# A change to a kernel

A Trainium2 kernel in raw Bass. Each change is traced through the code before it is run; then its result is given, and at the end why.

## The inputs

From the reference program:

~~~python
D_MODEL = 1024
BATCH = 1
SEQ = 128
DEPTH = 1
DEC_BATCH = 1
DEC_SEQ = 512
PAST_LEN = 128
GRID_W = 64
N_HEADS = 4
D_QK = 64
D_V = 128
ATTN_W = N_HEADS * D_V
CONV_W = D_MODEL - ATTN_W
CONV_K = 3
IN_W = 3 * ATTN_W + 3 * CONV_W
N_GROUPS = 4
EXP_PER_GROUP = 4
N_EXPERTS = N_GROUPS * EXP_PER_GROUP
TOP_K = 2
D_EXPERT = 512
ROPE_BASE = 10000.0
Q_BLOCK = 128
EPS = 1e-6
kernel_name = "hymba_diffattn_shortconv_hiermoe_dit_step"
_drawn_inputs = setup_inputs
def setup_inputs(seed: int = 0) -> dict:
    key = jax.random.key(seed)
    ks = jax.random.split(key, 26)
    def nrm(k, shape, s):
        return jax.random.normal(k, shape, jnp.float32) * s
    D = D_MODEL
    return {
        "x_prompt": nrm(ks[0], (BATCH, SEQ, D), 1.0),
        "x_sample": nrm(ks[1], (DEC_BATCH, DEC_SEQ, D), 1.0),
        "cache_k": nrm(ks[2], (DEC_BATCH, DEPTH, N_HEADS, PAST_LEN, 2 * D_QK), 1.0),
        "cache_v": nrm(ks[3], (DEC_BATCH, DEPTH, N_HEADS, PAST_LEN, D_V), 1.0),
        "c": nrm(ks[4], (DEC_BATCH, D), 1.0),
        "c_ctx": nrm(ks[5], (D,), 1.0),
        "w_mod": nrm(ks[6], (DEPTH, D, 6 * D), 0.5 * D ** -0.5),
        "b_mod": nrm(ks[7], (DEPTH, 6 * D), 0.02),
        "g_pre1": 1.0 + nrm(ks[8], (DEPTH, D), 0.02),
        "g_post1": 1.0 + nrm(ks[9], (DEPTH, D), 0.02),
        "g_pre2": 1.0 + nrm(ks[10], (DEPTH, D), 0.02),
        "g_post2": 1.0 + nrm(ks[11], (DEPTH, D), 0.02),
        "w_in": nrm(ks[12], (DEPTH, D, IN_W), D ** -0.5),
        "conv_w": nrm(ks[13], (DEPTH, CONV_K, CONV_W), CONV_K ** -0.5),
        "lambda_q1": nrm(ks[14], (DEPTH, D_QK), 0.1),
        "lambda_k1": nrm(ks[15], (DEPTH, D_QK), 0.1),
        "lambda_q2": nrm(ks[16], (DEPTH, D_QK), 0.1),
        "lambda_k2": nrm(ks[17], (DEPTH, D_QK), 0.1),
        "subln_g": 1.0 + nrm(ks[18], (DEPTH, D_V), 0.02),
        "w_o": nrm(ks[19], (DEPTH, D, D), D ** -0.5),
        "w_router_group": nrm(ks[20], (DEPTH, D, N_GROUPS), D ** -0.5),
        "w_router_expert": nrm(ks[21], (DEPTH, D, N_EXPERTS), D ** -0.5),
        "w_exp_gate": nrm(ks[22], (DEPTH, N_EXPERTS, D, D_EXPERT), D ** -0.5),
        "w_exp_up": nrm(ks[23], (DEPTH, N_EXPERTS, D, D_EXPERT), D ** -0.5),
        "w_exp_down": nrm(ks[24], (DEPTH, N_EXPERTS, D_EXPERT, D), D_EXPERT ** -0.5),
    }
def setup_inputs(seed=0):
    import zlib
    import numpy as np
    out = dict(_drawn_inputs(seed))
    spreads = {}
    factors = {'g_post2': 23.811, 'lambda_q1': 10.934}
    for name, (base, spread) in spreads.items():
        noise = np.random.default_rng([zlib.crc32(name.encode()), seed]).standard_normal(out[name].shape)
        drawn = base * np.exp(spread * noise) if base else spread * noise
        out[name] = __import__('jax').numpy.asarray(drawn.astype(out[name].dtype))
    for name, factor in factors.items():
        out[name] = (out[name] * factor).astype(out[name].dtype)
    return out
~~~

## The kernel

This version passes the check below. Parts that the changes do not touch are left out, as marked.

~~~python
import itertools
import math
from contextlib import ExitStack
import concourse.bass as bass
from concourse import mybir
F32 = mybir.dt.float32
F32R = mybir.dt.float32r
I32 = mybir.dt.int32
U32 = mybir.dt.uint32
ALU = mybir.AluOpType
ACT = mybir.ActivationFunctionType
AX = mybir.AxisListType.X
P = 128
# ... lines 14 to 16 left out
TB = (L_LAT + L_CTX) // P
CTX = TB - 1
# ... lines 19 to 36 left out
BLOCKS = (3, CTX, 0, 1, 2)
LOW, HIGH = 3 * P, 2 * P
EDGE = L_LAT + 2
def build(nc, a):
# ... lines 41 to 47 left out
    xs_d = nc.dram_tensor("expert_rows", [XS_TILES * P, D], F32).ap()
    os_d = xs_d
    ctx = ExitStack()
    with ctx:
        def sb(name, shape, dt=F32):
            return ctx.enter_context(nc.sbuf_tensor(name, shape, dt))
        def sem(name):
            return ctx.enter_context(nc.semaphore(name))
# ... lines 56 to 84 left out
        def col(i, n=1):
            return small[:, i:i + n]
        gpre1 = col(16, 8)
        convw = col(24, 12).rearrange("p (t c) -> p t c", t=3)
        subg = col(36)
        lamq = col(37, 2)
        A1 = col(40, 16).rearrange("p (c k) -> p c k", c=2)
        B1 = col(56, 16).rearrange("p (c k) -> p c k", c=2)
        ssq, rt, rstd = col(84, 5), col(89, 5), col(94, 5)
        lamp = col(99)
        nlam = col(100)
        epsc = col(101)
        lamw = col(102, 4)
        gate = col(106, 10).rearrange("p (j b) -> p j b", j=2)
        nm = col(116, 4).rearrange("p (u c) -> p u c", c=2)
        r2, tco = col(120, 2), col(122, 2)
        em, vv, fr = col(124, 4), col(128, 4), col(132, 4)
        rto = col(136, 4)
        ss2, rt2, rs2 = col(140, 5), col(145, 5), col(150, 5)
        ss3, rt3, rs3 = col(155, 5), col(160, 5), col(165, 5)
        ss4, rt4, rs4 = col(170, 5), col(175, 5), col(186, 5)
        sm = col(192, 40).rearrange("p (u c) -> p u c", c=2)
        oss = col(232, 20)
        logit = sb("logits", [P, TB, GROUPS + NEXP])
# ... lines 109 to 116 stand in the diff
            "mod_q mod_ev mod_sum mod_row col_mm a1_ready modst0 modst1 modout0 modout1 h_tr h_trc hT_lat hT_ctx "
            "z_mm roped v_done qk_tr qkT conv_mm conv_c conv_u conv_y cache_out "
            "s_mm neg_max exp0 exp1 p_ready p_tr pt_act pv_mm o_evac o_var o_root o_norm o_tr o_cat "
            "gate1_in scale2_in shift2_in gate2_in "
            "wo_mm wo_ev x2s rt2s rt3s h2s h2_tr h2T_ev lg_mm "
            "count_in first_oh first_half oh_ready cum_mm slots steer_ready zero_src zeroed scattered "
            "xs_in0 xs_in1 xs_tr xT_act g_mm u_mm sil act_a a_tr aT_ev dn_mm o_act os_out0 os_out1 "
            "ysq yrt yout y_dma dve_chain act_chain pool_chain").split()}
        def quarters(kind, c, lo=0, hi=4):
            return [(kind, c, r) for r in range(lo, hi)]
        def half(h):
            return quarters("mod", MOD_EARLY + h // 2, 2 * (h % 2), 2 * (h % 2) + 2)
        HALVES = {3: (0, 1), 4: (2,), 5: (3, 4), 6: (5,), 7: (6, 7), 8: (8,), 9: (9, 10), 10: (11,),
                  11: (12, 13), 12: (14,), 13: (15,)}
        SUM_AT = {4: 4, 5: 5, 7: 6, 8: 7, 9: 8, 11: 9, 12: 10, 14: 11}
        SPLITS = {2: quarters("in", 1, 0, 1), 3: quarters("in", 1, 1, 3), 4: quarters("in", 1, 3, 4)}
        for i in range(4):
            SPLITS[5 + i] = quarters("in", 2, i, i + 1)
            SPLITS[10 + i] = quarters("conv", 0, i, i + 1)
        STEP_SPLITS = {}
        for u, item, lo, hi in ((0, ("conv", 1), 0, 2), (1, ("conv", 1), 2, 4), (2, ("conv", 2), 0, 2), (3, ("conv", 2), 2, 3),
                                (4, ("conv", 2), 3, 4), (5, ("conv", 3), 0, 2), (6, ("conv", 3), 2, 3), (7, ("conv", 3), 3, 4),
# ... lines 139 to 149 left out
        at_ring = {item: q for q, item in enumerate(ring)}
        split_order = ([("in", c) for c in range(N_IN)] + [("conv", c) for c in range(4)] + [("o", c) for c in range(N_O)])
        place = {item: n for n, item in enumerate(split_order)}
# ... lines 153 to 196 left out
        def keys_of(u):
            return KEYS if BLOCKS[UNITS[u][1]] < CTX else L_CTX
# ... lines 199 to 209 left out
        gate2 = qkv[:, 4096:6144].rearrange("p (c d) -> p c d", c=2)
# ... lines 211 to 223 left out
                return raw[:, n - 4, :]
            o = (0, 1024, 6144, 7168)[n - 8]
            return qkv[:, o:o + 1024]
        def moe_sem(tile, j, r):
            n = pos(tile, j, r) % MOE_RAW
            return rawl[n - 4] if 4 <= n < 8 else rawl[RAW + (n if n < 4 else n - 4)]
        def moe_lo(tile, j, r):
            n = PRE_S + pos(tile, j, r) + 1
            return n if tile[0] is None else tile[0] * 24 + n
        def moe_loaded(tile, j, r):
            n = pos(tile, j, r)
            v = (raw_count[n % MOE_RAW - 4] if 4 <= n % MOE_RAW < 8 else 0) + 16 * (n // MOE_RAW + 1)
            return v if tile[0] is None else tile[0] * 32 + v
        xtile = [catT_mem[:, 0:1024], catT_mem[:, 1024:2048]]
        ostage = [catT_mem[:, 2048:3072], catT_mem[:, 3072:4096]]
        act_rows = qkv[:, 8192:8704]
        xS = hs[:, :, 0:1024].rearrange("p c (k t) -> p c k t", k=KC)
        aS = hs[:, :, 1024:1536].rearrange("p c (k t) -> p c k t", k=4)
        sil = work[:, 640:1152]
        last_oh = work[:, 1408:2048].rearrange("p (b s) -> p b s", b=TB)
        last_g = work[:, 1408:2048]
# ... lines 245 to 250 stand in the diff
        gathered = [sem(f"gathered{b}") for b in range(TB)]
        def qr(g):
            return work[:, 1024 + 512 * (g % 2):1536 + 512 * (g % 2)]
        rw = {}
        at = [0]
        def rwork(name, n):
            rw[name] = work[:, 1024 + at[0]:1024 + at[0] + n]
            at[0] += n
        for name, n in (("gm", 5), ("eq", 20), ("oh", 20), ("dg", 20), ("eg", 20), ("sg", 5), ("ps", 5), ("E", 80),
                        ("o1", 80), ("o2", 80), ("m1", 5), ("m2", 5), ("d2", 5), ("e2", 5), ("t80", 80), ("f", 5),
                        ("A", 96), ("R", 80), ("nt", 16), ("st", 16), ("b2", 16), ("r", 5), ("bA", 5), ("bB", 5),
                        ("tt", 16), ("cmp", 160), ("tile", 16), ("v", 5), ("np", 1), ("e1", 1), ("sl", 10), ("in", 10), ("io8", 16), ("e128", 16), ("c15", 16)):
            rwork(name, n)
        assert at[0] <= 1024
# ... lines 265 to 270 stand in the diff
        @block.sync
        def _(sp):
            for b in range(TB):
                src = a["x_sample"][0, b * P:(b + 1) * P, :] if b < CTX else a["x_prompt"][0, :, :]
                sp.dma_start(x[:, b, :], src).then_inc(x_in[b], 16)
            def early_panel(n):
                c = EARLY[n]
                for r in range(4):
                    j = 4 * n + r
                    if j >= 8:
                        sp.wait_ge(S["mod_q"], j - 7)
                    sp.dma_start(early_slot(j).rearrange("p (k n) -> p k n", k=2),
                                 w_mod[:, 2 * r:2 * r + 2, c * N:(c + 1) * N]).then_inc(early[j % 8], 16)
            def quarter_free(q):
                kind, c, r = ring[q]
                if kind == "mod":
                    sp.wait_ge(S["mod_q"], 4 * c + r + 1)
                else:
                    sp.wait_ge(S["lo"], 4 * place[kind, c] + r + 1)
            def ring_in(q):
                kind, c, r = ring[q]
                k = 2 * r
                if q >= RAW:
                    quarter_free(q - RAW)
                if kind == "conv":
                    for part in range(3):
                        o = 3 * N + part * N + c * P
                        sp.dma_start(raw[:, q % RAW, 0:6 * P].rearrange("p (k a n) -> p k a n", k=2, a=3)[:, :, part, :],
                                     w_in[:, k:k + 2, o:o + P]).then_inc(rawl[q % RAW], 16)
                else:
                    src = {"mod": w_mod, "in": w_in, "o": w_o}[kind]
                    sp.dma_start(raw[:, q % RAW, :].rearrange("p (k n) -> p k n", k=2),
                                 src[:, k:k + 2, c * N:(c + 1) * N]).then_inc(rawl[q % RAW], 16)
            early_panel(0)
            early_panel(1)
            for q in range(RAW):
                ring_in(q)
            early_panel(2)
            early_panel(3)
            for q in range(RAW, PRE_Q):
# ... lines 311 to 317 stand in the diff
            sp.wait_ge(S["modout1"], 16 * (N_MOD - MOD_EARLY) // 2)
            x_back(3)
            x_back(CTX)
            sp.wait_ge(S["conv_y"], 8)
            sp.wait_ge(S["zeroed"], 32 * XS_TILES)
            for c in range(2):
                row_in(gate1, 2, c, S["gate1_in"])
            sp.wait_ge(S["lo"], PRE_S)
            for c in range(2):
                row_in(scale2, 4, c, S["scale2_in"])
            for c in range(2):
                row_in(shift2, 3, c, S["shift2_in"])
            sp.wait_ge(S["pv_mm"], LAST + 1)
            sp.wait_ge(S["o_tr"], TB)
            for b in range(3):
                x_back(b)
            def expert_quarters(tile, j, src, e):
                for r in range(4):
                    out = moe_raw(tile, j, r)
                    n = pos(tile, j, r)
                    if tile[0] is None and n < MOE_RAW:
                        if n == 4:
                            sp.wait_ge(S["h2s"], TB)
                        elif n == 10:
                            sp.wait_ge(S["lg_mm"], TB)
                    else:
                        v = PRE_S + n - MOE_RAW + 1
                        sp.wait_ge(S["lo"], v if tile[0] is None else tile[0] * 24 + v)
                    rows = slice(2 * r, 2 * r + 2)
                    if src is w_ed:
# ... lines 348 to 350 left out
                    sp.dma_start(out, src[e, :, rows, :].rearrange("a p k n -> p (a k) n")
                                 ).then_inc(moe_sem(tile, j, r), 16)
            def rows_in(tile):
                p = tile[1] % 2
                sp.wait_ge(S["xs_tr"], lin(tile, 1, -1))
                at = lin(tile, P, 0)
                src = xs_d[at:at + P, :] if tile[0] is None else xs_d[bass.ds(at, P), :]
                sp.dma_start(xtile[p], src).then_inc(S[f"xs_in{p}"], 16)
            def expert_of(tile):
                if tile[0] is None:
                    return slice(tile[1], tile[1] + 1)
                e = sp.value_load(steer[0:1, bass.ds(lin(tile, 1, 0), 1)], min_val=0, max_val=NEXP - 1)
                return bass.ds(e, 1)
            def tile_in(tile):
                rows_in((tile[0], tile[1] + 1))
                e = expert_of(tile)
                expert_quarters(tile, 0, w_eg, e)
                expert_quarters(tile, 1, w_eu, e)
                expert_quarters(tile, 2, w_ed, expert_of((tile[0], tile[1] - 1)))
            expert_quarters((None, 0), 0, w_eg, slice(0, 1))
            expert_quarters((None, 0), 1, w_eu, slice(0, 1))
            expert_quarters((None, 1), 0, w_eg, slice(1, 2))
            expert_quarters((None, 1), 1, w_eu, slice(1, 2))
            sp.wait_ge(S["scattered"], 16 * 2 * TB)
            sp.wait_ge(S["xs_tr"], 1)
            sp.dma_start(xtile[1], xs_d[P:2 * P, :]).then_inc(S["xs_in1"], 16)
            sp.dma_start(xtile[0], xs_d[2 * P:3 * P, :]).then_inc(S["xs_in0"], 16)
            expert_quarters((None, 1), 2, w_ed, slice(0, 1))
            sp.wait_ge(S["steer_ready"], 1)
            later = sp.value_load(steer[0:1, 30:31], min_val=NEXP // 2 - 1, max_val=MAX_PAIRS - 1)
            with sp.Fori(0, later) as i:
                tile_in((i, 2))
                tile_in((i, 3))
            expert_quarters((later, 2), 0, w_ed, expert_of((later, 1)))
# ... lines 385 to 394 stand in the diff
            pool.memset(tri[:, :], 1.0).then_inc(S["pool_chain"], 1)
            pool.memset(bias_early, 0.0).then_inc(S["zero_pads"], 1)
            pool.memset(condz[:, :, :], 0.0).then_inc(S["zero_pads"], 1)
            pool.memset(ones[:, :], 1.0).then_inc(S["consts"], 1)
            pool.memset(epsc, EPS).then_inc(S["consts"], 1)
            pool.memset(col(181), 0.0).then_inc(S["os_out0"], 16)
            pool.memset(col(182), 0.0).then_inc(S["os_out1"], 16)
            pool.wait_ge(S["pool_chain"], 2)
            pool.affine_select(out=ident[:, :], in_=ident[:, :], compare_op=ALU.not_equal, fill=1.0, base=0,
                               pattern=[[-1, P]], channel_multiplier=1).then_inc(S["consts"], 1)
            pool.affine_select(out=tri[:, :], in_=tri[:, :], compare_op=ALU.is_gt, fill=0.0, base=0,
                               pattern=[[1, P]], channel_multiplier=-1).then_inc(S["consts"], 1)
            pool.iota(iota[:, 0:16], pattern=[[1, 16]], base=0, channel_multiplier=0,
                      allow_small_or_imprecise_dtypes=True).then_inc(S["consts"], 1)
            pool.wait_ge(S["a1_ready"], 2)
            with nc.allow_non_contiguous_dma(reason="tables by token and small rows"):
                for t in range(2):
                    pool.dma_start(rope[:, :, t, :], a["rope"][t, :, :].rearrange("(t p) d -> p t d", p=P)).then_inc(S["rope_in"], 16)
                pool.dma_start(ck, a["cache_k"].rearrange("b l h p d -> p (b l h) d")).then_inc(S["ck_in"], 16)
                pool.dma_start(V[:, 0, :].rearrange("p (h d) -> p h d", h=H), a["cache_v"].rearrange("b l h p d -> p (b l h) d")).then_inc(S["cv_in"], 16)
            def stage_mod(c):
                brow, grow, _ = mod_mem(c)
# ... lines 417 to 437 left out
            pool.wait_ge(S["zero_src"], 1)
            for t in range(XS_TILES):
                for j in range(2):
                    pool.dma_start(xs_d[t * P:(t + 1) * P, j * 512:(j + 1) * 512], zero_rows).then_inc(S["zeroed"], 16)
            pool.wait_ge(S["zeroed"], 32 * XS_TILES)
            for j in range(2):
                pool.wait_ge(S["slots"], j + 1)
                for b in range(TB):
                    pool.indirect_dma_start(out=xs_d[:, :], out_offset=bass.IndirectOffsetOnAxis(ap=idx[:, j, b:b + 1], axis=0),
                                            in_=h2[:, b, :], in_offset=None).then_inc(S["scattered"], 16)
            pool.wait_ge(S["steer_ready"], 1)
            pairs = pool.value_load(steer[0:1, 31:32], min_val=NEXP // 2, max_val=MAX_PAIRS)
            rest = pool.value_load(steer[0:1, 30:31], min_val=NEXP // 2 - 1, max_val=MAX_PAIRS - 1)
            pool.wait_ge(S["xs_tr"], lin((rest, 2), 1, 1))
            pool.wait_ge(S["lo"], moe_lo((rest, 1), 2, 3))
            pool.wait_ge(S["os_out0"], 16 * pairs + 16)
            pool.wait_ge(S["os_out1"], 16 * pairs)
            pool.wait_ge(S["last_oh"], 1)
            pool.tensor_tensor(col(180), epsc, epsc, ALU.add).then_inc(S["pool_chain"], 1)
            pool.wait_ge(S["pool_chain"], 3)
            for b in range(TB):
                for j in range(2):
# ... lines 460 to 465 stand in the diff
            def link(ins):
                n_chain[0] += 1
                ins.then_inc(S["act_chain"], 1)
                act.wait_ge(S["act_chain"], n_chain[0])
            act.dma_start(crow[0:KC, :], a["c"].rearrange("b (k p) -> (b k) p", p=P)).then_inc(S["cond_in"], 16)
            act.dma_start(crow[KC:2 * KC, :], a["c_ctx"].rearrange("(k p) -> k p", p=P)).then_inc(S["cond_in"], 16)
            act.dma_start(vrow[0:8, :], a["g_pre1"].rearrange("l (k p) -> (l k) p", p=P)).then_inc(S["stage_in"], 16)
            act.dma_start(vrow[8:20, :], a["conv_w"].rearrange("l t (c p) -> (l t c) p", p=P)).then_inc(S["stage_in"], 16)
            act.dma_start(vrow[20:21, :], a["subln_g"]).then_inc(S["stage_in"], 16)
            for r, pair in enumerate((("lambda_q1", "lambda_q2"), ("lambda_k1", "lambda_k2"))):
                for s, name in enumerate(pair):
                    act.dma_start(vrow[21 + r:22 + r, s * DQ:(s + 1) * DQ], a[name]).then_inc(S["stage_in"], 16)
            act.wait_ge(S["zero_pads"], 1)
            act.dma_start(bias_early[0:2, :], a["b_mod"][:, 0:MOD_EARLY * N].broadcast_to([2, MOD_EARLY * N])).then_inc(S["bmod_in"], 16)
            act.wait_ge(S["cond_in"], 32)
            nc.scalar.activation(crow, crow, ACT.Silu).then_inc(S["cond_rows"], 1)
            act.wait_ge(S["consts"], 5)
            nc.scalar.activation(col(184), epsc, ACT.Sqrt)
            def split_hi(item):
                kind, c, r = item
                n = place[kind, c]
                m = 6 * P if kind == "conv" else QUARTER
# ... lines 488 to 496 left out
            for b in range(TB):
                act.wait_ge(x_in[b], 16)
                link(nc.scalar.activation(junk, x[:, b, :], ACT.Square, accum_out=ssq[:, b:b + 1]))
            nc.scalar.activation(rt, ssq, ACT.Sqrt, bias=epsc, scale=1.0 / D).then_inc(S["rms1"], 1)
# ... lines 501 to 588 left out
            def o_root(i):
                act.wait_ge(S["o_var"], i + 1)
                nc.scalar.activation(rto, vv, ACT.Sqrt).then_inc(S["o_root"], 1)
# ... lines 592 to 601 left out
                    act.wait_ge(S["conv_y"], 2 * cb)
                nc.scalar.copy(Cst[:, 0:LOW], ps[:, CONV_BANK, 0:LOW])
                nc.scalar.copy(Cst[:, LOW:TOK], ps[:, CONV_BANK + 1, 0:HIGH]).then_inc(S["conv_c"], 1)
            def cat_hi(i):
                act.wait_ge(S["o_cat"], i + 1)
                act.wait_ge(S["conv_mm"], 12)
                b = BLOCKS[i]
                nc.scalar.copy(hs[:, 0, b * D:b * D + N], h2[:, b, 0:N]).then_inc(S["cat_hi"], 1)
            def conv_hi(i):
                act.wait_ge(S["conv_y"], 8)
                b = BLOCKS[i]
                nc.scalar.copy(hs[:, 0, b * D + N:(b + 1) * D], h2[:, b, N:D]).then_inc(S["cv_hi"], 1)
            def mixer_square(i):
                b = BLOCKS[i]
                banks = WO_BANK[i] * N
                act.wait_ge(S["wo_mm"], i + 1)
                link(nc.scalar.activation(h2[:, b, :], psf[:, banks:banks + D], ACT.Square, accum_out=ss2[:, b:b + 1]))
                if i < 2:
                    nc.scalar.copy(h2[:, b, :], psf[:, banks:banks + D]).then_inc(S["wo_ev"], 1)
            def mixer_root(i):
                b = BLOCKS[i]
                nc.scalar.activation(rt2[:, b:b + 1], ss2[:, b:b + 1], ACT.Sqrt, bias=epsc, scale=1.0 / D).then_inc(S["rt2s"], 1)
# ... lines 624 to 629 stand in the diff
                act.wait_ge(S["h2_tr"], i + 1)
                if i >= 2:
                    act.wait_ge(S["lg_mm"], i - 1)
                nc.scalar.copy(h2T[i % 2], psf[:, 3072:4096]).then_inc(S["h2T_ev"], 1)
            exps(0)
            for u in range(LAST + 1):
                if u < 12 and u % 3 == 0:
                    conv_out(u)
                if u == 14:
                    mixer_square(0)
                elif u == 17:
                    mixer_square(1)
                for item in STEP_SPLITS.get(u, ()):
                    split_hi(item)
                pt_out(u)
                if u < LAST:
                    exps(u + 1)
                if u == 14:
                    mixer_root(0)
                elif u == 17:
                    mixer_root(1)
                elif u == 15:
# ... lines 652 to 715 left out
            def out_rows(tile):
# ... lines 717 to 723 left out
                dst = os_d[at:at + P, :] if i is None else os_d[bass.ds(at, P), :]
                act.dma_start(dst, ostage[p]).then_inc(S[f"os_out{p}"], 16)
# ... lines 726 to 741 left out
            xT_hi((None, 0))
            split_expert((None, 1), 0)
            act.wait_ge(S["steer_ready"], 1)
            gate_act((None, 0))
            xT_hi((None, 1))
            act.wait_ge(S["last_tr"], 1)
            nc.scalar.copy(last_g[:, 0:N], ps[:, 5, :])
            nc.scalar.copy(last_g[:, N:TB * P], ps[:, 6, 0:P]).then_inc(S["last_ev"], 1)
            expert_tile((None, 1))
            later = act.value_load(steer[0:1, 30:31], min_val=NEXP // 2 - 1, max_val=MAX_PAIRS - 1)
            with act.Fori(0, later) as i:
                expert_tile((i, 2))
                expert_tile((i, 3))
            split_expert((later, 2), 0)
            aT_hi((later, 1))
            out_rows((later, 0))
            def gated_row(b):
                act.wait_ge(gathered[b], 32)
                nc.scalar.activation(yg(b, 1), yg(b, 1), ACT.Identity, scale=gate[:, 1, b:b + 1]).then_inc(S["yg1"], 1)
            def row_square(b):
                y = psf[:, LAST_BANKS[b] * N:LAST_BANKS[b] * N + D]
# ... lines 763 to 773 stand in the diff
        @block.vector
        def _(dve):
            n_chain = [0]
            def link(ins):
                n_chain[0] += 1
                ins.then_inc(S["dve_chain"], 1)
                dve.wait_ge(S["dve_chain"], n_chain[0])
            tt, ts, stt = nc.vector.tensor_tensor, nc.vector.tensor_scalar, nc.vector.scalar_tensor_tensor
            dve.wait_ge(S["consts"], 5)
            nc.vector.reduce_sum(sel[:, :], ident[:, :].rearrange("p (j m) -> p m j", j=4)[:, 0:2, :], axis=AX).then_inc(S["sel_ready"], 1)
            dve.wait_ge(S["cond_tr"], 1)
            dve.wait_ge(S["zero_pads"], 2)
            nc.vector.tensor_copy(condz[:, :, 0:2].rearrange("p k c -> p c k"),
                                  ps[:, 7, 0:2 * KC].rearrange("p (c k) -> p c k", c=2)).then_inc(S["cond_cols"], 1)
            dve.wait_ge(S["vec_tr"], 1)
            link(nc.vector.tensor_copy(small[:, 16:39], ps[:, 6, 0:23]))
            link(ts(subg, subg, 1.0 - LAM_INIT, None, ALU.mult))
            tt(lamp, lamq[:, 0:1], lamq[:, 1:2], ALU.mult).then_inc(S["lam_prod"], 1)
            dve.wait_ge(S["rms1"], 1)
            link(nc.vector.reciprocal(rstd, rt))
            for b in range(TB):
                ts(x[:, b, :], x[:, b, :], rstd[:, b:b + 1], None, ALU.mult).then_inc(S["xn_ready"], 1)
            def split_lo(item):
                kind, c, r = item
# ... lines 798 to 802 left out
            def mod_rows_out(n):
# ... lines 804 to 807 left out
                tt(rows_early[n % 2], ps[:, 4 + n % 2, :], bias_early[:, c * N:(c + 1) * N], ALU.add).then_inc(S["mod_ev"], 1)
            def mod_columns(f):
# ... lines 810 to 814 left out
                stt(A1[:, 0, ks], sc[:, 0, :], 1.0, gpre1[:, ks], ALU.add, ALU.mult)
                link(stt(A1[:, 1, ks], sc[:, 1, :], 1.0, gpre1[:, ks], ALU.add, ALU.mult))
                ts(col(183), epsc, 1.0, None, ALU.mult).then_inc(S["a1_ready"], 1)
            def hf_rows(k):
                return work[:, TOK * (k % 2):TOK * (k % 2 + 1)]
            def h_ctx(k):
# ... lines 821 to 824 left out
                ts(hf_rows(k)[:, L_LAT:TOK], ps[:, 2, o:o + P], A1[:, 1, k:k + 1], B1[:, 1, k:k + 1],
                   ALU.mult, ALU.add).then_inc(S["hf_ctx"], 1)
# ... lines 827 to 860 left out
            def rope_rows(g):
                b = g % TB
                src = ps[:, (3, 6, 7)[g] if g < 3 else g % 2, :]
# ... lines 864 to 866 left out
                if b == CTX:
                    nc.vector.tensor_copy(qr(g), src).then_inc(S["roped"], 1)
# ... lines 869 to 875 left out
                tt(t1.rearrange("p (g d) -> p g d", g=8), src.rearrange("p (g d) -> p g d", g=8), cos, ALU.mult).then_inc(S["dve_chain"], 1)
                n_chain[0] += 1
                sv = src.rearrange("p (g a s d) -> p g a s d", g=8, a=2, s=2)
# ... lines 879 to 886 left out
                tt(qr(g), t1, t2, ALU.add).then_inc(S["roped"], 1)
            def mod_row(c):
# ... lines 889 to 893 left out
                src = ps[0:2, mod_bank(c), :]
                if c in norm_of:
                    link(tt(row, src, brow, ALU.add))
                    one = 1.0 if c in (8, 9) else 0.0
                    stt(row, row, one, grow, ALU.add, ALU.mult).then_inc(S["mod_row"], 1)
                else:
                    tt(row, src, brow, ALU.add).then_inc(S["mod_row"], 1)
# ... lines 901 to 917 left out
            link(ts(nlam, nlam, -LAM_INIT, None, ALU.add))
# ... lines 919 to 926 left out
            def combine(u):
# ... lines 928 to 932 left out
                link(stt(t, sm[:, u, 0:1], nlam, r, ALU.mult, ALU.mult))
                stt(p, e2_mem[:, 0:nk], t, p, ALU.mult, ALU.add).then_inc(S["p_ready"], 1)
# ... lines 935 to 940 left out
            def conv_taps(cb):
# ... lines 942 to 944 left out
                link(stt(taps, CU[:, 1:n + 1], convw[:, 1, cb:cb + 1], taps, ALU.mult, ALU.add))
                link(stt(taps, CU[:, 2:n + 2], convw[:, 2, cb:cb + 1], taps, ALU.mult, ALU.add))
# ... lines 947 to 951 left out
                   two(work, LOW, P + 2), ALU.mult).then_inc(S["conv_y"], 1)
            def block_var(i):
                dve.wait_ge(S["o_evac"], H * (i + 1))
                s1 = sm[:, H * i:H * (i + 1), 0]
                link(stt(em, s1, EPS, s1, ALU.mult, ALU.mult))
                stt(vv, oss[:, H * i:H * (i + 1)], 1.0 / DV, em, ALU.mult, ALU.add).then_inc(S["o_var"], 1)
            def block_norm(i):
                dve.wait_ge(S["o_root"], i + 1)
                link(nc.vector.reciprocal(fr, rto))
                tt(o_rows, o_rows, fr.rearrange("p (h o) -> p h o", o=1).broadcast_to([P, H, DV]), ALU.mult).then_inc(S["o_norm"], 1)
            def cat_lo(i):
                b = BLOCKS[i]
                dve.wait_ge(S["cat_hi"], i + 1)
                tt(hs[:, 1, b * D:b * D + N], h2[:, b, 0:N], hs[:, 0, b * D:b * D + N].bitcast(F32), ALU.subtract).then_inc(S["cat_lo"], 1)
            def conv_lo(i):
                b = BLOCKS[i]
                dve.wait_ge(S["cv_hi"], i + 1)
                tt(hs[:, 1, b * D + N:(b + 1) * D], h2[:, b, N:D], hs[:, 0, b * D + N:(b + 1) * D].bitcast(F32),
                   ALU.subtract).then_inc(S["cv_lo"], 1)
            def mixer_add(i):
                b = BLOCKS[i]
                c = 1 if b == CTX else 0
# ... lines 974 to 980 stand in the diff
                tt(x[:, b, :], x[:, b, :], h2[:, b, :], ALU.add).then_inc(S["x2s"], 1)
            def second_norm(i):
                b = BLOCKS[i]
                c = 1 if b == CTX else 0
                dve.wait_ge(S["scale2_in"], 32)
                dve.wait_ge(S["shift2_in"], 32)
                dve.wait_ge(S["rt3s"], i + 1)
                link(nc.vector.reciprocal(rs3[:, b:b + 1], rt3[:, b:b + 1]))
                link(stt(h2[:, b, :], x[:, b, :], rs3[:, b:b + 1], scale2[:, c, :], ALU.mult, ALU.mult))
                tt(h2[:, b, :], h2[:, b, :], shift2[:, c, :], ALU.add).then_inc(S["h2s"], 1)
            maxes(0)
            combine(0)
            for u in range(LAST + 1):
                splits = STEP_SPLITS.get(u, ())
                if u < 12 and u % 3 == 1:
                    conv_gate(u // 3)
                elif u < 12 and u % 3 == 2:
                    conv_out(u // 3)
                if u < LAST:
                    maxes(u + 1)
                for item in splits[0:1]:
# ... lines 1002 to 1047 left out
            link(ts(rw["io8"], iota[:, 0:16], -1.0, 16.0, ALU.mult, ALU.add))
            link(ts(rw["e128"], iota[:, 0:16], float(P), None, ALU.mult))
            link(ts(rw["c15"], rw["e128"], -1.0, float((NEXP - 1) * P), ALU.mult, ALU.add))
# ... lines 1051 to 1063 left out
            link(stt(v3("oh"), v3("dg"), 0.0, ranked(GROUPS), ALU.is_equal, ALU.mult))
# ... lines 1065 to 1068 left out
            link(ts(v4(v3("t80")), oh4, -1.0, BIG, ALU.add, ALU.mult))
            link(tt(v3("E"), E16, v3("t80"), ALU.add))
            first_max(v3("o1"), v3("E"), rw["m1"], NEXP)
            link(stt(v3("E"), v3("o1"), -4 * BIG, v3("E"), ALU.mult, ALU.add))
            first_max(v3("o2"), v3("E"), rw["m2"], NEXP)
            tt(rw["A"][:, 0:80], rw["o1"], rw["o2"], ALU.add).then_inc(S["oh_ready"], 1)
# ... lines 1075 to 1078 left out
            link(ts(rw["m1"], rw["e2"], 1.0, None, ALU.add))
# ... lines 1080 to 1085 left out
            link(stt(rw["v"], v3("R")[:, :, 0], 1.0, rw["A"][:, 0:80].rearrange("p (b n) -> p b n", b=TB)[:, :, 0], ALU.add, ALU.mult))
# ... lines 1087 to 1091 left out
            for j in range(2, 5):
                link(stt(rw["nt"], cntp, float(P * j), rw["nt"], ALU.is_gt, ALU.add))
            link(nc.vector.tensor_tensor_scan(rw["st"], ones[:, 0:16], rw["nt"], 0.0, ALU.mult, ALU.add))
            link(tt(rw["b2"], rw["st"], rw["nt"], ALU.subtract))
            link(stt(rw["b2"], rw["b2"], float(P), rw["c15"], ALU.mult, ALU.add))
            every = lambda name: rw[name].rearrange("p (o n) -> p o n", o=1).broadcast_to([P, TB, 16])
            rw["slot"] = rw["E"]
            link(tt(v3("slot"), v3("R"), every("e128"), ALU.add))
            link(stt(v3("t80"), v3("R"), float(P), every("b2"), ALU.is_ge, ALU.mult))
            link(tt(v3("slot"), v3("slot"), v3("t80"), ALU.add))
            dve.wait_ge(S["h2s"], TB)
            for j, o in enumerate(("o1", "o2")):
# ... lines 1104 to 1118 left out
            link(ts(rw["np"][:, :], rw["np"][:, :], float(NEXP // 2), None, ALU.add))
            link(nc.vector.tensor_copy(steer[0:1, 31:32], rw["np"][0:1, :]))
            link(ts(steer[0:1, 30:31], rw["np"][0:1, :], -1.0, None, ALU.add))
            ts(rw["e1"], rw["np"], float(2 * P), float(-P - 1), ALU.mult, ALU.add).then_inc(S["steer_ready"], 1)
# ... lines 1123 to 1148 left out
            link(tt(rw["in"], rw["in"], rw["sl"], ALU.add))
            link(ts(rw["in"], rw["in"], float(ZERO_ROW), None, ALU.min))
            link(nc.vector.tensor_copy(early_idx[:, :, :], rw["in"].rearrange("p (j b) -> p j b", j=2)))
            for b in range(TB):
                link(ts(last_oh[:, b, :], count, last_u[:, TB + b:TB + b + 1], rw["e2"][:, b:b + 1], ALU.is_equal, ALU.mult))
                link(stt(last_oh[:, b, :], count, last_u[:, b:b + 1], last_oh[:, b, :], ALU.is_equal, ALU.add))
                ins = ts(last_oh[:, b, :], last_oh[:, b, :], gate[:, 0, b:b + 1], None, ALU.mult)
            ins.then_inc(S["last_oh"], 1)
            xT_lo((None, 0), (1,))
            split_lo_moe((None, 0), 1)
            split_lo_moe((None, 1), 0)
            gated((None, 0))
            xT_lo((None, 1))
            expert_tile((None, 1))
            later = dve.value_load(steer[0:1, 30:31], min_val=NEXP // 2 - 1, max_val=MAX_PAIRS - 1)
            with dve.Fori(0, later) as i:
                expert_tile((i, 2))
                expert_tile((i, 3))
            split_lo_moe((later, 2), 0)
            aT_lo((later, 1))
            dve.wait_ge(S["gate2_in"], 32)
            later_out = dve.value_load(steer[0:1, 31:32], min_val=NEXP // 2, max_val=MAX_PAIRS)
            dve.wait_ge(S["os_out1"], 16 * later_out)
            def row_sum(b):
                dve.wait_ge(S["yg1"], b + 1)
                stt(yg(b, 0), yg(b, 0), gate[:, 0, b:b + 1], yg(b, 1), ALU.mult, ALU.add).then_inc(S["ysq"], 1)
            def last_half(h):
                dve.wait_ge(S["dn_last"], h + 1)
                nc.vector.tensor_copy(last_out[:, h * N:(h + 1) * N], ps[:, 5 + h, :]).then_inc(S["last_rows"], 1)
            def row_out(b):
                c = 1 if b == CTX else 0
# ... lines 1180 to 1185 stand in the diff
            last_half(1)
# ... lines 1187 to 1195 stand in the diff
            def part_ready(n, k):
                if k % 2 == 0:
                    pe.wait_ge(S["lo"], 4 * n + k // 2 + 1)
            PASSES = ((0, 0), (0, 1), (1, 0))
            def mod_early(n):
                if n >= 2:
                    pe.wait_ge(S["a1_ready"], 1)
                for k in range(KC):
                    if n == 1 and k == 4:
                        mod_cols(0)
                    j = 4 * n + k // 2
                    if k % 2 == 0:
                        pe.wait_ge(early[j % 8], 16 * (j // 8 + 1))
                    g = 32 * (k % 4)
                    ins = mm(ps[g:g + 32, 4 + n % 2, :], condz[:, k, :], early_slot(j)[:, (k % 2) * N:(k % 2 + 1) * N],
                             start=(k < 4), stop=(k >= 4))
                    if k % 2:
                        ins.then_inc(S["mod_q"], 1)
            def mod_cols(n):
                pe.wait_ge(S["mod_ev"], n + 1)
                for j in range(4):
                    ins = mm(ps[:, 4 + n % 2, 2 * j:2 * j + 2], rows_early[n % 2][:, j * P:(j + 1) * P], sel[:, :], start=True, stop=True)
# ... lines 1218 to 1239 left out
            def ctx_transposes(f):
# ... lines 1241 to 1244 left out
                for j in range(4):
                    k = 4 * f + j
                    ins = nc.tensor.transpose(ps[:, 2, j * P:(j + 1) * P], x[:, CTX, k * P:(k + 1) * P], ident[:, :])
# ... lines 1248 to 1254 left out
            def z_first(k):
# ... lines 1256 to 1258 left out
                for g, bank in enumerate((3, 6, 7)):
# ... lines 1260 to 1363 left out
            def wo_chunk(i, j, k):
                b, banks = BLOCKS[i], WO_BANK[i]
                if j == 0 and k == KC // 2:
                    pe.wait_ge(S["cv_lo"], i + 1)
# ... lines 1368 to 1378 left out
            def scores(u):
# ... lines 1380 to 1388 left out
                if b < CTX:
# ... lines 1390 to 1406 left out
            def pv(u):
# ... lines 1408 to 1410 left out
                for j in range(nb):
                    kb = j if BLOCKS[i] < CTX else 5
# ... lines 1413 to 1526 left out
            def last_transposes():
                pe.wait_ge(S["last_oh"], 1)
                for b in range(TB):
                    ins = nc.tensor.transpose(ps[:, 5 + b // 4, (b % 4) * P:(b % 4 + 1) * P], last_oh[:, b, :], ident[:, :])
                ins.then_inc(S["last_tr"], 1)
            def last_down(tile, turn):
                pe.wait_ge(S["aT_lo"], lin(tile, 1, 1))
                pe.wait_ge(S["o_act"], lin(tile, 1, 0))
                for half in range(2):
# ... lines 1536 to 1540 left out
                    ins.then_inc(S["dn_last"], 1)
# ... lines 1542 to 1544 left out
            def row_add(b):
                pe.wait_ge(S["ysq"], b + 1)
                for half in range(2):
                    ins = mm(ps[:, LAST_BANKS[b] + half, :], ident[:, :], yg(b, 0)[:, half * N:(half + 1) * N], start=False, stop=True)
                ins.then_inc(S["y_mm"], 1)
            def expert_tile(tile):
                gate_up(tile)
                x_transposes((tile[0], tile[1] + 1))
                if tile[0] is None:
                    pe.wait_ge(S["last_ev"], 1)
# ... lines 1555 to 1564 left out
                    ins.then_inc(S["first_half"], 1)
            ins.then_inc(S["xs_tr"], 1)
            pe.wait_ge(S["steer_ready"], 1)
            gate_up((None, 0))
            x_transposes((None, 1))
            a_transposes((None, 0))
            last_transposes()
            expert_tile((None, 1))
            later = pe.value_load(steer[0:1, 30:31], min_val=NEXP // 2 - 1, max_val=MAX_PAIRS - 1)
            with pe.Fori(0, later) as i:
                expert_tile((i, 2))
                expert_tile((i, 3))
            keep_busy(12)
            last_down((later, 1), (later, 2))
            pe.wait_ge(S["xT_lo"], lin((later, 2), 2, 2))
            pe.wait_ge(S["last_rows"], 1)
            last_add(0, 0)
            last_add(1, 0)
            pe.wait_ge(S["last_rows"], 2)
            last_add(0, 1)
            row_add(0)
            last_add(1, 1)
# ... lines 1587 to 1593 stand in the diff
_INS = ["x_prompt", "x_sample", "cache_k", "cache_v", "c", "c_ctx", "w_mod", "b_mod", "g_pre1", "g_post1", "g_pre2",
        "g_post2", "w_in", "conv_w", "lambda_q1", "lambda_k1", "lambda_q2", "lambda_k2", "subln_g", "w_o",
        "w_router_group", "w_router_expert", "w_exp_gate", "w_exp_up", "w_exp_down"]
_OUTS = [("out_ctx", (1, 128, 1024)), ("out_lat", (1, 512, 1024)),
         ("out_k", (1, 1, 4, 128, 128)), ("out_v", (1, 1, 4, 128, 128))]
def rope_tables():
    import numpy as np
    t = np.arange(L_LAT)
    inv = (np.float32(10000.0) ** (-np.arange(16, dtype=np.float32) / np.float32(16))).astype(np.float32)
    ar = (t // 64).astype(np.float32)[:, None] * inv
    ac = (t % 64).astype(np.float32)[:, None] * inv
    ang = np.concatenate([ar, ar, ac, ac], -1)
    sign = np.concatenate([-np.ones(16), np.ones(16)] * 2).astype(np.float32)
    return np.stack([np.cos(ang), np.sin(ang) * sign]).astype(np.float32)
def kernel(**inputs):
    import numpy as np
    import concourse.bacc as bacc
    from concourse.bass_utils import run_bass_kernel_spmd
    nc = bacc.Bacc("TRN2", target_bir_lowering=False, num_devices=1)
    arrays, aps = {}, {}
    for name in _INS:
        v = np.ascontiguousarray(inputs[name])
# ... lines 1616 to 1624 left out
~~~

## The check

Each version is built for the chip and then run in the instruction-level simulator with its race detector on. The run must end, and the outputs must be finite and agree with the reference within bounds. A version can fail by a data race, a semaphore race, a deadlock, NaN or inf, wrong values, a read of memory that it has not written, or a refusal by the build. The simulator fills memory that was never written with NaN and refuses most reads of bytes that still belong to an earlier tile.

## Change 1, to the kernel above

~~~diff
--- before.py
+++ after.py
@@ -109,8 +109,7 @@
         rawl = [sem(f"raw_loaded{i}") for i in range(MOE_RAW)]
         early = [sem(f"early_loaded{i}") for i in range(8)]
         x_in = [sem(f"x_in{b}") for b in range(TB)]
-        x_again = [sem(f"x_again{b}") for b in range(TB)]
-        S = {n: sem(n) for n in ("yg1 last_oh last_tr last_ev dn_last last_rows y_mm cv_hi cv_lo "
+        S = {n: sem(n) for n in ("yg1 yscaled x_out last_oh last_tr last_ev dn_last last_rows y_mm cv_hi cv_lo "
             "stage_in cond_in vec_tr rope_in ck_in cv_in wr_in "
             "hi lo cond_rows cond_tr cond_cols sel_ready zero_pads bmod_in hf_lat hf_ctx cat_hi cat_lo xT_lo aT_lo consts rms1 xn_ready "
             "lam_prod lam_mm lam_cp lam_exp "
@@ -245,6 +244,7 @@
         last_u = small[:, 0:10]
         early_idx = sb("early_slots", [P, 2, TB], U32)
         LAST_BANKS = (0, 2, 6, 4, 0)
+        ADDED = (0, 1)
         ZERO_ROW = 2 * MAX_PAIRS * P
         oneh = work[:, 0:640].rearrange("p (b s) -> p b s", b=TB)
         count = condz[:, :, :].rearrange("p k c -> p (k c)")[:, 0:P]
@@ -265,6 +265,8 @@
         ymem = ([raw[:, n, :] for n in range(RAW)] + [qkv[:, 2048:3072], qkv[:, 3072:4096]]
                 + [catT_mem[:, n * D:(n + 1) * D] for n in (0, 1, 2, 4)])
         last_out = ostage[1]
+        def out_block(b):
+            return a["out_lat"][0, b * P:(b + 1) * P, :] if b < CTX else a["out_ctx"][0, :, :]
         def yg(b, j):
             return ymem[2 * b + j]
         block = ctx.enter_context(nc.Block())
@@ -311,7 +313,7 @@
                 ring_in(q)
             def x_back(b):
                 src = a["x_sample"][0, b * P:(b + 1) * P, :] if b < CTX else a["x_prompt"][0, :, :]
-                sp.dma_start(x[:, b, :], src).then_inc(x_again[b], 16)
+                sp.dma_start(x[:, b, :], src).then_inc(x_in[b], 16)
             def row_in(out, v, c, done):
                 sp.dma_start(out[:, c, :], mod_d[c:c + 1, v * D:(v + 1) * D].broadcast_to([P, D])).then_inc(done, 16)
             sp.wait_ge(S["modout0"], 16 * (N_MOD - MOD_EARLY) // 2)
@@ -385,10 +387,9 @@
             sp.wait_ge(S["lo"], moe_lo((later, 1), 1, 3))
             for c in range(2):
                 row_in(gate2, 5, c, S["gate2_in"])
-            for b in range(TB):
-                sp.wait_ge(S["yout"], b + 1)
-                dst = a["out_lat"][0, b * P:(b + 1) * P, :] if b < CTX else a["out_ctx"][0, :, :]
-                sp.dma_start(dst, yg(b, 1)).then_inc(S["y_dma"], 16)
+            for n, b in enumerate(range(len(ADDED), TB)):
+                sp.wait_ge(S["yout"], n + 1)
+                sp.dma_start(out_block(b), yg(b, 1)).then_inc(S["y_dma"], 16)
         @block.gpsimd
         def _(pool):
             pool.memset(ident[:, :], 0.0).then_inc(S["pool_chain"], 1)
@@ -460,6 +461,10 @@
                     pool.indirect_dma_start(out=yg(b, j), out_offset=None, in_=os_d[:, :],
                                             in_offset=bass.IndirectOffsetOnAxis(ap=early_idx[:, j, b:b + 1], axis=0)
                                             ).then_inc(gathered[b], 16)
+            pool.wait_ge(S["x_out"], 16 * len(ADDED))
+            for b in ADDED:
+                pool.wait_ge(S["yscaled"], b + 1)
+                pool.dma_start(out_block(b), yg(b, 1), accum_op=ALU.add).then_inc(S["y_dma"], 16)
         @block.scalar
         def _(act):
             n_chain = [0]
@@ -624,6 +629,8 @@
             def x2_square(i):
                 b = BLOCKS[i]
                 act.wait_ge(S["x2s"], i + 1)
+                if b in ADDED:
+                    act.dma_start(out_block(b), x[:, b, :]).then_inc(S["x_out"], 16)
                 link(nc.scalar.activation(h2[:, b, :], x[:, b, :], ACT.Square, accum_out=ss3[:, b:b + 1]))
                 nc.scalar.activation(rt3[:, b:b + 1], ss3[:, b:b + 1], ACT.Sqrt, bias=epsc, scale=1.0 / D).then_inc(S["rt3s"], 1)
             def h2T_out(i):
@@ -763,11 +770,11 @@
                 act.wait_ge(S["y_mm"], b + 1)
                 link(nc.scalar.activation(yg(b, 1), y, ACT.Square, accum_out=ss4[:, b:b + 1]))
                 nc.scalar.activation(rt4[:, b:b + 1], ss4[:, b:b + 1], ACT.Sqrt, bias=epsc, scale=1.0 / D).then_inc(S["yrt"], 1)
-            for b in range(TB):
+            nc.scalar.activation(col(184), epsc, ACT.Sqrt)
+            gated_row(0)
+            for b in range(1, TB):
                 gated_row(b)
-                if b >= 2:
-                    row_square(b - 2)
-            row_square(TB - 2)
+                row_square(b - 1)
             row_square(TB - 1)
             act.wait_ge(S["y_dma"], 16 * TB)
             act.wait_ge(S["cache_out"], 32)
@@ -974,7 +981,7 @@
                 banks = WO_BANK[i] * N
                 rows = h2[:, b, :] if i < 2 else psf[:, banks:banks + D]
                 dve.wait_ge(S["gate1_in"], 32)
-                dve.wait_ge(x_again[b], 16)
+                dve.wait_ge(x_in[b], 32)
                 dve.wait_ge(S["rt2s"], i + 1)
                 link(nc.vector.reciprocal(rs2[:, b:b + 1], rt2[:, b:b + 1]))
                 link(stt(h2[:, b, :], rows, rs2[:, b:b + 1], gate1[:, c, :], ALU.mult, ALU.mult))
@@ -1180,6 +1187,9 @@
                 y = psf[:, LAST_BANKS[b] * N:LAST_BANKS[b] * N + D]
                 dve.wait_ge(S["yrt"], b + 1)
                 link(nc.vector.reciprocal(rs4[:, b:b + 1], rt4[:, b:b + 1]))
+                if b in ADDED:
+                    stt(yg(b, 1), y, rs4[:, b:b + 1], gate2[:, c, :], ALU.mult, ALU.mult).then_inc(S["yscaled"], 1)
+                    return
                 link(stt(yg(b, 0), y, rs4[:, b:b + 1], gate2[:, c, :], ALU.mult, ALU.mult))
                 tt(yg(b, 1), yg(b, 0), x[:, b, :], ALU.add).then_inc(S["yout"], 1)
             last_half(0)
@@ -1187,9 +1197,9 @@
             row_sum(0)
             row_sum(1)
             for b in range(TB):
+                row_out(b)
                 if b + 2 < TB:
                     row_sum(b + 2)
-                row_out(b)
         @block.tensor
         def _(pe):
             mm = nc.tensor.matmul
@@ -1587,7 +1597,7 @@
             row_add(1)
             for b in range(2, TB):
                 if b == TB - 1:
-                    pe.wait_ge(S["yout"], 1)
+                    pe.wait_ge(S["yscaled"], 1)
                 last_add(b, 0)
                 last_add(b, 1)
                 row_add(b)
~~~

### Trace

1. Hunks in order.
   - Semaphores: the five `x_again` go; `yscaled` and `x_out` arrive.
   - `ADDED = (0, 1)` and `out_block(b)` are defined.
   - `x_back` now increments `x_in[b]`.
   - The SP output loop covers b = 2, 3, 4, waiting on `yout` at n + 1.
   - Pool gains a wait on `x_out` and two accumulating DMAs from `yg(b, 1)`, with `y_dma`.
   - `x2_square` on ACT gains a DMA of `x[:, b, :]` to the output, with `x_out`.
   - The ACT tail gains a Sqrt into `col(184)` and runs `row_square` one block earlier.
   - `mixer_add` waits on `x_in[b]` at 32.
   - `row_out` for b in `ADDED` writes `yg(b, 1)` straight from PSUM, increments `yscaled` and returns.
   - The DVE tail runs `row_out(b)` before `row_sum(b + 2)`.
   - The PE wait on `yout` becomes one on `yscaled`.

2. Merged semaphore. `sp.dma_start(x[:, b, :], src).then_inc(x_in[b], 16)` now runs twice per block, so `x_in[b]` ends at 32. The first waiter is `act.wait_ge(x_in[b], 16)`. The Trainium skill's DMA page warns that two DMAs in flight on one semaphore can fill each other's count. Could the reload be in flight with the first load? SP reaches `x_back(3)` only past `sp.wait_ge(S["modout1"], ...)`. That needs mod rows added on DVE by `mod_row`, defined among code whose calls are left out; DVE passes `dve.wait_ge(S["rms1"], 1)` at its start. `rms1` is incremented after the ACT loop that waits on all five `x_in[b]`. So each first load has landed and its 16-wait has passed before a reload starts. The value 32 at `dve.wait_ge(x_in[b], 32)` therefore means the reload landed. The removed `x_again` waits have no other printed user.

3. The copy of x to the output. `BLOCKS = (3, CTX, 0, 1, 2)`, so b = 0 is i = 2 and b = 1 is i = 3. ACT waits on `x2s` at 3 and then 4. DVE increments `x2s` on `tt(x[:, b, :], x[:, b, :], h2[:, b, :], ALU.add)`, so the bytes are final when the DMA is issued from the ACT queue. Does anything overwrite `x[:, 0, :]` or `x[:, 1, :]` while the DMA reads? `x_back(0..2)` precede `mixer_add` through the 32-wait. `ymem` is made of `raw`, `qkv` and `catT_mem`, not x. The old `row_out` read x for those blocks at the very end, so the data stays intact. The DMA only reads x, as the Square beside it does. Nothing overlaps.

4. Accumulating DMA. `pool.dma_start(out_block(b), yg(b, 1), accum_op=ALU.add)` is issued from Pool, which the Trainium skill's DMA page names as the queue that accumulates. That page also warns that an accumulate beside another access of the same bytes loses writes. The other access is the x copy; `pool.wait_ge(S["x_out"], 16 * len(ADDED))` is 32, the full total of both copies, so no partial count can pass it. The two accumulates touch rows 0–127 and 128–255 of `out_lat`, disjoint. SP skips b = 0 and 1 because `range(len(ADDED), TB)` starts at 2, so no plain store competes. No destination element is named twice. Both sides are fp32, so no cast occurs.

5. Source of the accumulate. Is `yg(b, 1)` final? `row_out` writes it by `stt(...)` with `yscaled`. From the gather on, the earlier users of those bytes are: the gather, `gated_row`, the read in `row_sum(b)`, and the Square's main output in `row_square(b)`. The Square is linked on ACT before the Sqrt that increments `yrt`; DVE waits on `yrt` at b + 1. The Square itself waits on `y_mm`, after `ysq`, after `row_sum(b)`. So the write follows all of them. The value is the normalised y times gate2, and the DMA adds x: the same sum as the old `tt`. Pool waits on `yscaled` at 1 for b = 0 and 2 for b = 1; DVE runs `row_out` in that order.

6. Legality of the new `stt`. It has one PSUM tensor `y`, a `[P, 1]` scalar from SBUF, and `gate2` in SBUF: the same inputs as the old line, with a different SBUF output of 1024 columns. `rs4` is written by a linked reciprocal, so the scalar is not read stale.

7. Output counts. SP waits on `yout` at 1, 2, 3; DVE increments `yout` for b = 2, 3, 4. They match. `y_dma` gets 3 × 16 from SP and 2 × 16 from Pool, 80, and `act.wait_ge(S["y_dma"], 16 * TB)` is 80. Only the whole total satisfies it, so no subset of increments can be mistaken for it.

8. Deadlock in the tail, run by hand.
   - ACT: gated 0, gated 1, square 0, gated 2, square 1, gated 3, square 2, gated 4, square 3, square 4.
   - DVE: sum 0, sum 1, out 0, sum 2, out 1, sum 3, out 2, sum 4, out 3, out 4.
   - Square 0 needs `y_mm` 1, hence sum 0, hence gated 0: done.
   - Out 0 needs square 0. Sum 2 needs `yg1` 3, and gated 2 follows square 0 on ACT.
   - Square 1 needs only sum 1, already behind.
   - Square 2 needs sum 2, behind out 0. Square 3 needs sum 3, behind out 1, which needs square 1.
   - Square 4 needs sum 4, behind out 2, which needs square 2.
   - PE before b = 4 waits on `yscaled` 1, from out 0, long before.
   
   The `gathered[b]` waits depend on Pool, which issues all gathers before its new waits. No cycle forms.

9. PSUM banks. `LAST_BANKS = (0, 2, 6, 4, 0)`: block 4 reuses banks 0 and 1. PE's first write there follows `yscaled` ≥ 1, incremented by the `stt` that reads those banks; ACT's square 0 finished before it through `yrt`. Earlier squares now overlap other work: square 1 on banks 2–3 may run beside out 0 on 0–1 and PE on 6–7, all different banks. `row_out(b)` never meets `row_square(b)`.

10. The extra Sqrt into `col(184)`. `epsc` is still the bias of the later Sqrt, so it is written. The printed columns leave 184 free (`col(183)` below, `rs4` from 186); its previous writer is an earlier ACT instruction, followed by many linked ones on the same FIFO engine. Left-out lines could name it, but no other printed line does.

11. Names. `out_block` is defined before `nc.Block()`, and `a` is the build argument. The semaphore count falls by three.

12. Weighing. No printed fault survives. The riskiest access is the Pool accumulate onto DRAM rows written by the ACT queue; `pool.wait_ge(S["x_out"], 16 * len(ADDED))` closes it, with `yscaled` covering its source. Remaining doubt lies in builder checks on `accum_op` or in left-out lines. The forecast is that this version passes.

Verdict before the run: it passes the check (chance of passing: 86 in 100).

### Result

The version failed with a semaphore race.

~~~text
SemaphoreRace: SP (I-607) increments semaphore 242:y_dma from 32 to 48 and is not ordered after Pool (I-5757)'s wait for it >= 32, which can be met by Pool (I-830) (incremented it to 16), Pool (I-832) (incremented it to 32) and also by Pool (I-832) (incremented it to 32) and this update: on hardware the wait may pass after either.
~~~

## Trying a fix

The message names three increments of `y_dma`: two by Pool (I-830 and I-832, to 16 and 32) and one by SP (I-607, from 32 to 48). The Pool increments match the two accumulating DMAs for `ADDED`; SP's comes from its output loop. Step 7 of the trace adds these to 80 for ACT's wait, but I-5757 is a Pool wait for 32. No printed Pool line makes it, so it is likely a closing wait on Pool's own DMAs. SP's stores follow only `yout`, so one could replace a Pool increment in that 32. The change's `then_inc(S["y_dma"], 16)` on Pool's DMA set this off. Pool's DMAs need a semaphore that no other engine increments, and ACT must wait for both totals. Ordering SP after an unprinted wait is no option. `x_out` and each `x_in[b]` already have one issuer.

~~~diff
--- before.py
+++ after.py
@@ -110,5 +110,5 @@
         early = [sem(f"early_loaded{i}") for i in range(8)]
         x_in = [sem(f"x_in{b}") for b in range(TB)]
-        S = {n: sem(n) for n in ("yg1 yscaled x_out last_oh last_tr last_ev dn_last last_rows y_mm cv_hi cv_lo "
+        S = {n: sem(n) for n in ("yg1 yscaled x_out y_add last_oh last_tr last_ev dn_last last_rows y_mm cv_hi cv_lo "
             "stage_in cond_in vec_tr rope_in ck_in cv_in wr_in "
             "hi lo cond_rows cond_tr cond_cols sel_ready zero_pads bmod_in hf_lat hf_ctx cat_hi cat_lo xT_lo aT_lo consts rms1 xn_ready "
@@ -465,5 +465,5 @@
             for b in ADDED:
                 pool.wait_ge(S["yscaled"], b + 1)
-                pool.dma_start(out_block(b), yg(b, 1), accum_op=ALU.add).then_inc(S["y_dma"], 16)
+                pool.dma_start(out_block(b), yg(b, 1), accum_op=ALU.add).then_inc(S["y_add"], 16)
         @block.scalar
         def _(act):
@@ -777,5 +777,6 @@
                 row_square(b - 1)
             row_square(TB - 1)
-            act.wait_ge(S["y_dma"], 16 * TB)
+            act.wait_ge(S["y_dma"], 16 * (TB - len(ADDED)))
+            act.wait_ge(S["y_add"], 16 * len(ADDED))
             act.wait_ge(S["cache_out"], 32)
         @block.vector
~~~

`y_add` reaches 32 from Pool's two DMAs alone, so a Pool wait for 32 counts exactly those. `y_dma` reaches 48 from SP's three stores, and ACT waits for 48 and 32, both full totals. The change removed five semaphores and added two, so one more still leaves fewer than before. No data ordering moves. The remaining risk is a second fault hidden behind this one, perhaps in the accumulate or in left-out lines; a pass is likely. Chance of passing: 88 in 100.

The patched version passed the check.

The run confirms that with `y_add` counting Pool's accumulates and `y_dma` SP's stores, the race is gone; the patched version was not run on a chip. It does not show what emits Pool's wait: "likely a closing wait" is a guess. "SP's stores follow only `yout`" is too narrow, since SP first passes waits such as the one on `lo`. The patch cures the fault and gives up no overlap, only one more semaphore.

## Why change 1 failed

An increment that a wait did not count, and that could replace one that it counted, must be ordered after the wait or after the increments that it counted; SP's was ordered after neither. Before the change, SP alone incremented `y_dma` in the printed lines.

The Trainium skill's DMA page warns that DMAs sharing a semaphore can pass a wait early, so an early pass is possible on a chip. Whether it harms is unsettled: ACT waited for all 80.

The trace in hindsight. Step 7 went wrong: "Only the whole total satisfies it, so no subset of increments can be mistaken for it." The arithmetic is right for ACT's wait at 80, but that was assumed to be the only wait on `y_dma`. Step 4 checked memory order between the queues and likewise left the shared count alone.

Pool's wait is not printed, but the sharing is. In the printed lines, Pool DMA semaphores such as `zeroed`, `scattered` and `gathered` receive Pool increments only. The diff put Pool's DMAs on SP's semaphore with no order between the queues' completions, so a wait for one queue's share of the 80 was open to the other's increments. The DMA page's caution, cited in step 2 for `x_in`, was applied to `y_dma` in step 7 only for ACT's printed wait. Step 12's "No printed fault survives." falls with step 7; it placed the remaining doubt on `accum_op` or left-out lines, not on the sharing. The patched version passed with the accumulates, the copies of x and the reordered tail unchanged.

To carry over. When a change moves some DMAs of a counted semaphore to another queue, give each queue its own semaphore: a total that is safe for the printed wait does not protect a wait on one queue's share, such as the one Pool held here.
